# A change to a kernel

A Trainium2 kernel in raw Bass. Each change is traced through the code before it is run; then its result is given, and at the end why.

## The inputs

From the reference program:

~~~python
D_MODEL = 1024
BATCH = 1
SEQ = 256
DEPTH = 2
DEC_BATCH = 1
DEC_SEQ = 1024
PAST_LEN = 256
GRID_W = 64
N_HEADS = 16
HEAD_DIM = D_MODEL // N_HEADS
WIN_H = 8
WIN_W = 16
Q_BW = WIN_W
KEY_BW = 2 * WIN_W
CTX_QBLOCK = 128
D_FF = ((8 * D_MODEL // 3 + 255) // 256) * 256
N_BANDS = 16
PE_DIM = 1 + 2 * N_BANDS
FILT_W = 64
MOD_SHIFT = 0.05
DECAY_MIN = math.log(1e2) / 1.5
DECAY_MAX = math.log(1e2) / 0.3
N_HY = (DEPTH + 1) // 2
N_NA = DEPTH // 2
ALPHA = (2 * DEPTH) ** 0.25
BETA = (8 * DEPTH) ** -0.25
LN_EPS = 1e-5
kernel_name = "hyena_natten_deepnorm_dit_step"
_drawn_inputs = setup_inputs
def setup_inputs(seed: int = 0) -> dict:
    key = jax.random.key(seed)
    ks = iter(jax.random.split(key, 40))
    f32 = jnp.float32
    def nrm(shape, scale):
        return jax.random.normal(next(ks), shape, f32) * scale
    D = D_MODEL
    return {
        "x_prompt": nrm((BATCH, SEQ, D), 1.0),
        "x_sample": nrm((DEC_BATCH, DEC_SEQ, D), 1.0),
        "cache_k": nrm((DEC_BATCH, N_NA, N_HEADS, PAST_LEN, HEAD_DIM), 1.0),
        "cache_v": nrm((DEC_BATCH, N_NA, N_HEADS, PAST_LEN, HEAD_DIM), 1.0),
        "c": nrm((DEC_BATCH, D), 1.0),
        "c_ctx": nrm((D,), 1.0),
        "ada_w": nrm((DEPTH, D, 6 * D), 0.5 * D ** -0.5),
        "ada_b": nrm((DEPTH, 6 * D), 0.02),
        "ln1_g": 1.0 + nrm((DEPTH, D), 0.02),
        "ln1_b": nrm((DEPTH, D), 0.02),
        "ln2_g": 1.0 + nrm((DEPTH, D), 0.02),
        "ln2_b": nrm((DEPTH, D), 0.02),
        "ffn_w_in": nrm((DEPTH, D, 2 * D_FF), D ** -0.5),
        "ffn_w_out": nrm((DEPTH, D_FF, D), BETA * D_FF ** -0.5),
        "hy_w_in": nrm((N_HY, D, 3 * D), D ** -0.5),
        "hy_sconv_w": nrm((N_HY, 3, 3 * D), 3 ** -0.5),
        "hy_sconv_b": nrm((N_HY, 3 * D), 0.02),
        "hy_pe_w1": nrm((N_HY, PE_DIM, FILT_W), PE_DIM ** -0.5),
        "hy_pe_b1": nrm((N_HY, FILT_W), 0.02),
        "hy_pe_w2": nrm((N_HY, FILT_W, FILT_W), FILT_W ** -0.5),
        "hy_pe_b2": nrm((N_HY, FILT_W), 0.02),
        "hy_pe_w3": nrm((N_HY, FILT_W, 2 * D), FILT_W ** -0.5),
        "hy_sin_freq": 1.0 + nrm((N_HY, 2, FILT_W), 0.1),
        "hy_decay": jax.random.uniform(next(ks), (N_HY, 2 * D), f32, DECAY_MIN, DECAY_MAX),
        "hy_bias": nrm((N_HY, D), 1.0),
        "hy_w_out": nrm((N_HY, D, D), BETA * D ** -0.5),
        "na_w_qkv": nrm((N_NA, D, 3 * D), D ** -0.5),
        "na_rpb": nrm((N_NA, N_HEADS, 2 * WIN_H - 1, 2 * WIN_W - 1), 0.1),
        "na_w_out": nrm((N_NA, D, D), BETA * D ** -0.5),
    }
def setup_inputs(seed=0):
    import zlib
    import numpy as np
    out = dict(_drawn_inputs(seed))
    spreads = {}
    factors = {'cache_k': 8.0, 'cache_v': 7.547, 'na_rpb': 64.0}
    for name, (base, spread) in spreads.items():
        noise = np.random.default_rng([zlib.crc32(name.encode()), seed]).standard_normal(out[name].shape)
        drawn = base * np.exp(spread * noise) if base else spread * noise
        out[name] = __import__('jax').numpy.asarray(drawn.astype(out[name].dtype))
    for name, factor in factors.items():
        out[name] = (out[name] * factor).astype(out[name].dtype)
    return out
~~~

## The kernel

This version passes the check below. Parts that the changes do not touch are left out, as marked.

~~~python
import concourse.bass as bass
from concourse import mybir
from collections import namedtuple
from contextlib import ExitStack
import math
import numpy as np
F32 = mybir.dt.float32
F32R = mybir.dt.float32r
BF16 = mybir.dt.bfloat16
ALU = mybir.AluOpType
ACT = mybir.ActivationFunctionType
AX = mybir.AxisListType
# ... lines 13 to 29 left out
RPB_H, RPB_W = 23, 63
# ... lines 31 to 34 left out
E_FILT, E_IN, E_FWD, E_INV, E_OUT, E_FFN, E_QKV = 10, 24, 9, 24, 8, 6 * FC, 24
def hyena_natten_step(nc, t):
    ctx = ExitStack()
    with ctx:
        names = [0]
        def sb(name, shape, dt=F32, where=ctx):
            names[0] += 1
            return where.enter_context(nc.sbuf_tensor(f"{name}_{names[0]}", shape, dt))
        def sem(name, where=ctx):
            names[0] += 1
            if where is ctx:
                return ctx.enter_context(nc.semaphore(f"{name}_{names[0]}"))
            handle = nc.alloc_semaphore(f"{name}_{names[0]}")
            stage_sems.append(handle)
            return handle
# ... lines 50 to 88 left out
        w_loaded = [sem("w_loaded0"), sem("w_loaded1")]
        w_hi, w_split, w_used = sem("w_hi"), sem("w_split"), sem("w_used")
        def at(c, i=None, n=0):
            return c if i is None or n == 0 else i * n + c
        def load_entry(sp, c, src, i=None, n=0, width=1024):
            if c >= 2:
                sp.wait_ge(w_split, at(c - 1, i, n))
            sp.dma_start(raw[:, c % 2, 0:width], src).then_inc(w_loaded[c % 2], 16)
        def split_hi(act, c, i=None, n=0, width=1024):
            s = c % 2
            act.wait_ge(w_loaded[s], at(16 * (c // 2) + 16, i, 8 * n))
            if c >= 2:
                act.wait_ge(w_used, at(c - 1, i, n))
            act.activation(wh[:, s, 0:width], raw[:, s, 0:width], ACT.Copy).then_inc(w_hi, 1)
        def split_lo(pool, c, i=None, n=0, width=1024):
            s = c % 2
            pool.wait_ge(w_hi, at(c + 1, i, n))
            pool.tensor_tensor(wl[:, s, 0:width], raw[:, s, 0:width], wh[:, s, 0:width].bitcast(F32),
                               ALU.subtract).then_inc(w_split, 1)
# ... lines 108 to 119 left out
        def modulation(dve, done, layer, sc, sh, ln):
            m0 = layer * 48
            scale, shift = mod[:, m0 + sc * 8:m0 + sc * 8 + 8, :], mod[:, m0 + sh * 8:m0 + sh * 8 + 8, :]
            dve.tensor_scalar(aff[:, 0, :, :], scale, 1.0, None, ALU.add).then_inc(done, 1)
# ... lines 124 to 126 left out
            else:
                g = ln_p[:, ln, :].unsqueeze(2).to_broadcast([128, 8, 2])
                b = ln_p[:, ln + 1, :].unsqueeze(2).to_broadcast([128, 8, 2])
                dve.tensor_tensor(aff[:, 1, :, :], aff[:, 0, :, :], b, ALU.mult).then_inc(done, 1)
                dve.wait_ge(done, 2)
                dve.tensor_tensor(aff[:, 1, :, :], aff[:, 1, :, :], shift, ALU.add).then_inc(done, 1)
                dve.tensor_tensor(aff[:, 0, :, :], aff[:, 0, :, :], g, ALU.mult).then_inc(done, 1)
                dve.tensor_scalar(axs[:, :, :], ln_p[:, ln:ln + 2, :], ALPHA, None, ALU.mult).then_inc(done, 1)
            dve.wait_ge(done, 5)
        e0 = 0
        t_h, t_l = [x[:, :, :].rearrange("p k t -> p (k t)").rearrange("p (n d) -> p n d", n=10) for x in (a_h, a_l)]
        with stage() as st:
            ei = E_FILT
            base = (nc.sbuf_base + 31) // 32 * 32
            sb("arena_f", [128, 25600], F32, st)
            def place(name, at_byte, shape, dt=F32):
                return nc.alloc_sbuf_tensor_at(f"{name}_f", shape, dt, offset=at_byte).ap()
# ... lines 144 to 173 left out
            pt = st.enter_context(nc.psum_tensor("ps_tr", [128, 512], F32))
            pa = st.enter_context(nc.psum_tensor("ps_ad", [128, 512], F32))
            m_in, c_in, hdb_ok, mlp_mm, arg_ok, dve_s, hd_ok = [
                sem(n, st) for n in ("m_in", "c_in", "hdb_ok", "mlp_mm", "arg_ok", "dve_s", "hd_ok")]
            f_w = [sem(f"f_w{b}", st) for b in range(2)]
            g_out = [sem(f"g_out{b}", st) for b in range(4)]
            ag_in = [sem(f"ag_in{b}", st) for b in range(8)]
            x_in = [sem(f"x_in{k}", st) for k in range(KT)]
            dec_ok, pe_k, win_ok, ker_ok, pq_ok, ph_ok, pl_ok, dft, odd_ok, spec_ev, pe_c, mod_ok = [
                sem(n, st) for n in ("dec_ok", "pe_k", "win_ok", "ker_ok", "pq_ok", "ph_ok", "pl_ok", "dft", "odd_ok", "spec_ev",
                                 "pe_c", "mod_ok")]
            coef, xh_ok, xm_ok, xl_p, xl_v = [sem(n, st) for n in ("coef", "xh_ok", "xm_ok", "xl_p", "xl_v")]
            z_ok, conv, cst, s_ok, fold, tr, th_ok, tl_ok, s_out, x0_out, a_in, cb_in, cb_ok, ad_ok = [
                sem(n, st) for n in ("z_ok", "conv", "cst", "s_ok", "fold", "tr", "th_ok", "tl_ok", "s_out", "x0_out",
# ... lines 188 to 194 stand in the diff
            def gbank(g):
                return pg[1][:, g % 2 * 512:g % 2 * 512 + 512]
            def basis_part(j, hl):
                return bas[j // 5][:, j % 5, hl, :]
            def made_in(s):
# ... lines 200 to 211 left out
            def _(sp):
                for dst, src in ((feats[:, :], t["feats"]), (w1[:, :], t["pe_w1"]), (w2[:, :], t["pe_w2"]),
                                 (fcol[:, :], t["fcol"])):
                    sp.dma_start(dst, src).then_inc(m_in, 16)
                for dst, src in ((cvec[:, :, :], t["cvec"]), (negt[:, :], t["negt"]), (par[:, :], t["par"]),
                                 (ident[:, :], t["ident"])):
                    sp.dma_start(dst, src).then_inc(c_in, 16)
# ... lines 219 to 236 left out
                for s in range(40):
# ... lines 238 to 253 left out
                    if s == 20:
                        load_entry(sp, ei, wsrc(ei))
                        load_entry(sp, ei + 1, wsrc(ei + 1))
                for b in range(4):
                    sp.wait_ge(g_out[b], 320)
                sp.sem_inc(x0_out, 1)
                def load_ada(n):
                    if n >= 2:
                        sp.wait_ge(ad_ok, 2 * n - 2)
                    sp.dma_start(awr[n % 2], t["ada_t"][n, :, :].rearrange("p (a k) -> p a k", k=128)).then_inc(a_in[n % 2], 16)
                sp.wait_ge(dft, 40)
                sp.dma_start(cb[:, :, :], t["crow"]).then_inc(cb_in, 16)
                load_ada(0)
                load_ada(1)
                for i in range(4):
                    for cc in range(2):
# ... lines 270 to 285 stand in the diff
            @block.gpsimd
            def _(pool):
                pool.memset(meanw[:, :], 1.0 / D)
                pool.memset(eps[:, :], EPS)
# ... lines 290 to 315 left out
                split_lo(pool, ei)
                split_lo(pool, ei + 1)
                for k in range(0, KT, 2):
                    x_low(k)
                for i in range(4):
                    for j in range(6):
                        split_lo(pool, ei + 2 + j, i, 6)
            @block.scalar
            def _(act):
                def basis_hi(j):
# ... lines 326 to 329 left out
                    act.activation(basis_part(j, 0)[:, 0:w], raw[:, j % 2, 0:w], ACT.Copy).then_inc(w_hi, 1)
# ... lines 331 to 339 left out
                def pq_high(g):
# ... lines 341 to 345 left out
                    act.activation(pq_h[g // 10 % 2][:, g % 10, :, :], pq[:, g % 2, :, :], ACT.Copy).then_inc(ph_ok, 1)
                def odd_half(s):
# ... lines 348 to 350 left out
                    act.activation(odd[:, s % 2, :], bank(s)[:, 256:512], ACT.Copy).then_inc(odd_ok, 1)
# ... lines 352 to 369 left out
                act.activation(hdb[:, 0, :], hd2[:, 0:128], ACT.Copy).then_inc(hd_ok, 1)
                act.activation(hdb[:, 1, :], hd2[:, LS:LS + 128], ACT.Copy).then_inc(hd_ok, 1)
# ... lines 372 to 379 left out
                for s in range(40):
# ... lines 381 to 391 left out
                    if q == 3 and j < 2:
                        split_hi(act, ei + j)
# ... lines 394 to 397 left out
                def high(i, cc, r):
                    b0, b1, src = TR[r]
                    act.wait_ge(tr, 1 + i * 6 + (3 * cc + r + 1))
                    act.activation(t_h[:, b0:b1, slice(i * 256 + 128 * cc, i * 256 + 128 * cc + 128)],
                                   src[:, 0:128 * (b1 - b0)].rearrange("p (b c) -> p b c", c=128),
                                   ACT.Copy).then_inc(th_ok, 1)
                act.wait_ge(cb_in, 16)
                act.activation(cb[:, :, :], cb[:, :, :], ACT.Silu).then_inc(cb_ok, 1)
                for i in range(4):
# ... lines 407 to 415 stand in the diff
                                dst = za
                            elif role == 1:
                                act.wait_ge(x0_out, 1 + i * 32 + 16 * cc)
                                dst = zb
                            else:
                                act.wait_ge(s_out, i * 32 + (16 * cc + 16))
                                act.wait_ge(fold, i * 2 + (cc + 1))
                                dst = zb
# ... lines 424 to 430 stand in the diff
                dve.wait_ge(m_in, 64)
                for layer, (b, q) in enumerate(((0, 2), (1, 3))):
                    dve.wait_ge(mlp_mm, layer + 1)
                    dve.tensor_scalar(arg[:, :], ps_mlp[0:FILT, 0:TOK], fcol[:, b:b + 1],
                                      fcol[:, q:q + 1], ALU.add, ALU.mult).then_inc(dve_s, 1)
                    dve.wait_ge(dve_s, 5 * layer + 1)
                    dve.tensor_scalar(cyc[:, :], arg[:, :], 1.0 / (2 * math.pi), MAGIC, ALU.mult,
                                      ALU.add).then_inc(dve_s, 1)
# ... lines 439 to 441 left out
                    dve.scalar_tensor_tensor(arg[:, :], cyc[:, :], -TWO_PI_HI, arg[:, :], ALU.mult,
                                             ALU.add).then_inc(dve_s, 1)
                    dve.wait_ge(dve_s, 5 * layer + 4)
                    dve.scalar_tensor_tensor(arg[:, :], cyc[:, :], -TWO_PI_LO, arg[:, :], ALU.mult,
                                             ALU.add).then_inc(dve_s, 1)
# ... lines 447 to 451 left out
                dve.sem_inc(spec_ev, 1)
                dve.sem_inc(conv, 1)
                dve.sem_inc(tl_ok, 1)
                def generate(g):
# ... lines 456 to 458 left out
                    dve.scalar_tensor_tensor(ker, ker, 0.05, gbank(g), ALU.add, ALU.mult).then_inc(ker_ok, 1)
# ... lines 460 to 462 left out
                    dve.tensor_tensor(pq[:, g % 2, 0, :], win[:, g % 2, 0, :], win[:, g % 2, 1, :], ALU.add)
                    dve.tensor_tensor(pq[:, g % 2, 1, :], win[:, g % 2, 0, :], win[:, g % 2, 1, :],
                                      ALU.subtract).then_inc(pq_ok, 1)
                def combine(s):
# ... lines 467 to 471 left out
                    dve.tensor_tensor(gout[:, s % 4, 0, :], even, odd[:, s % 2, :], ALU.add)
                    if j % 2 == 0:
                        ins = dve.tensor_tensor(gout[:, s % 4, 1, :], even, odd[:, s % 2, :], ALU.subtract)
                    else:
                        ins = dve.scalar_tensor_tensor(gout[:, s % 4, 1, :], even, -1.0, odd[:, s % 2, :], ALU.mult, ALU.add)
                    ins.then_inc(spec_ev, 1)
                def x_low(k):
                    dve.wait_ge(xh_ok, k + 1)
                    r = xr[k // 4][:, k % 4, 1, :]
                    for p, (p0, p1) in enumerate(PARTS):
                        ins = dve.tensor_scalar(r[:, p0:p1], r[:, p0:p1], aff[:, 0, k, p:p + 1], aff[:, 1, k, p:p + 1],
                                                ALU.mult, ALU.add)
# ... lines 484 to 489 left out
                for s in range(40):
# ... lines 491 to 493 left out
                    if s == 20:
                        dve.wait_ge(pe_c, 16)
                        dve.tensor_tensor(mod[:, 0:16, :], pa[:, 0:32].rearrange("p (a b) -> p a b", b=2),
                                          adab[:, 0:16].unsqueeze(2).to_broadcast([128, 16, 2]), ALU.add).then_inc(mod_ok, 1)
# ... lines 498 to 503 left out
                def low(i, cc, r):
                    b0, b1, src = TR[r]
                    dve.wait_ge(th_ok, i * 6 + (3 * cc + r + 1))
                    cs = slice(i * 256 + 128 * cc, i * 256 + 128 * cc + 128)
                    dve.tensor_tensor(t_l[:, b0:b1, cs], src[:, 0:128 * (b1 - b0)].rearrange("p (b c) -> p b c", c=128),
                                      t_h[:, b0:b1, cs].bitcast(F32), ALU.subtract).then_inc(tl_ok, 1)
                def ada_rows(tiles):
                    for n in tiles:
                        if n == 0:
                            dve.wait_ge(cb_ok, 1)
                        dve.wait_ge(a_in[n % 2], 16 * (n // 2) + 16)
                        for q in range(2):
                            if n or q:
                                dve.wait_ge(ad_ok, 2 * n + q)
                            dve.tensor_tensor_reduce(out=junk, in0=awr[n % 2], in1=cb[:, q, :].rearrange("p (a k) -> p a k", k=128),
                                                     scale=1.0, scalar=0.0, op0=ALU.mult, op1=ALU.add,
                                                     accum_out=acc_a[:, n, q:q + 1]).then_inc(ad_ok, 1)
                for i in range(4):
                    for cc in range(2):
                        for role in range(3):
# ... lines 524 to 529 stand in the diff
                            for n, (p0, p1) in enumerate(PARTS):
                                ins = dve.scalar_tensor_tensor(z[:, p0 + 1:p1], src[:, p0:p1 - 1], w[:, 0, 0:1],
                                                               z[:, p0 + 1:p1], ALU.mult, ALU.add)
                            ins.then_inc(cst, 1)
                            dve.wait_ge(cst, i * 6 + (j + 1))
                            for n, (p0, p1) in enumerate(PARTS):
                                ins = dve.scalar_tensor_tensor(z[:, p0:p1 - 1], src[:, p0 + 1:p1], w[:, 0, 2:3],
                                                               z[:, p0:p1 - 1], ALU.mult, ALU.add)
                            ins.then_inc(conv, 1)
                            if role == 1:
                                dve.wait_ge(conv, 1 + i * 6 + (j + 1))
                                dve.tensor_tensor(zb[:, :], zb[:, :], za[:, :], ALU.mult).then_inc(s_ok, 1)
                                dve.wait_ge(s_ok, i * 2 + (cc + 1))
                                for p0, p1 in PARTS:
                                    h = (p1 - p0) // 2
                                    back = zb[:, p1 - 1:p0 + h - 1:-1]
# ... lines 546 to 558 stand in the diff
                                              adab[:, 16:40].unsqueeze(2).to_broadcast([128, 24, 2]), ALU.add)
            @block.tensor
            def _(pe):
                def early_tile(m):
                    if m == 0:
# ... lines 564 to 566 left out
                    for k in range(8):
                        last = pe.matmul(pa[:, 2 * m:2 * m + 2], w[:, k * 128:k * 128 + 128], silc[:, k, :],
# ... lines 569 to 580 left out
                def transform(s):
# ... lines 582 to 584 left out
                    if s == 30:
                        pe.sem_inc(w_used, 10)
# ... lines 587 to 621 left out
                pe.sem_inc(tr, 1)
                pe.wait_ge(spec_ev, 41)
                pe.wait_ge(mod_ok, 1)
                def transposes(r):
                    b0, b1, dst = TR[r]
                    for b in range(b0, b1):
                        last = pe.transpose(dst[:, (b - b0) * 128:(b - b0) * 128 + 128], za[:, b * 128:b * 128 + 128],
                                            ident[:, :])
                    last.then_inc(tr, 1)
                for i in range(4):
                    for cc in range(2):
# ... lines 633 to 655 stand in the diff
        w0 = e0
        with stage() as st:
            base = (nc.sbuf_base + 31) // 32 * 32
            sb("arena_c", [128, 25600], F32, st)
            def place(name, at_byte, shape, dt=F32):
                return nc.alloc_sbuf_tensor_at(f"{name}_c", shape, dt, offset=base + at_byte).ap()
            ib_h = place("ib_hi", 0, [128, 18, 512], F32R)
# ... lines 663 to 686 stand in the diff
            def _(sp):
                def load_y(n):
                    if n < E_INV:
                        src = y_d[n // 3, n % 3, :, :, :].rearrange("p f n -> p (f n)")
                        load_entry(sp, e0 + n, src[:, 0:entry_width(n)], width=entry_width(n))
# ... lines 692 to 702 stand in the diff
                        sp.wait_ge(y_out[0], 256)
                        load_y(0)
                        load_y(1)
                    for hf in range(2):
                        sp.wait_ge(y_ok, 2 * f + hf + 1)
                        for pm in range(2):
                            if f < 8:
                                dst = y_d[4 * hf:4 * hf + 4, (pm + f) % 2, :, f, :]
                            else:
                                dst = y_d[4 * hf:4 * hf + 4, 2, :, 2 * (f - 8) + pm, :]
                            sp.dma_start(dst.rearrange("c p n -> p c n"),
                                         yb[:, hf, pm, :].rearrange("p (c n) -> p c n", n=128)).then_inc(y_out[hf], 16)
                for hf in range(2):
                    sp.wait_ge(y_out[hf], 320)
                for c in range(8):
                    if c >= 2:
                        sp.wait_ge(al_ok, c - 1)
                    sp.dma_start(sx[:, c % 2, 0:TOK], s_d[c, :, :]).then_inc(sx_in[c % 2], 16)
                    sp.dma_start(sx[:, c % 2, TOK:2 * TOK], x0_d[c, :, :]).then_inc(sx_in[c % 2], 16)
                    for j in range(3):
                        load_y(3 * c + j + 2)
# ... lines 724 to 739 stand in the diff
                        split_lo(pool, e0 + n, width=entry_width(n))
            @block.scalar
            def _(act):
                for f in range(10):
                    for hf in range(2):
# ... lines 745 to 753 stand in the diff
                        split_hi(act, e0)
                split_hi(act, e0 + 1)
                for c in range(8):
                    for j in range(3):
                        n = 3 * c + j + 2
                        split_hi(act, e0 + n, width=entry_width(n))
# ... lines 760 to 766 stand in the diff
                        if j == 2:
                            act.activation(yt[:, LS:TOK], pi[c % 2][:, 1024:1280], ACT.Copy).then_inc(yp_ok, 1)
                    act.wait_ge(g_ok, c + 1)
                    act.activation(a_h[:, c, :], yt[:, :], ACT.Copy).then_inc(ah_ok, 1)
# ... lines 771 to 792 stand in the diff
                    dve.wait_ge(w_hi, e0 + 3 * c + 1)
                    dve.wait_ge(w_split, e0 + 3 * c)
                    dve.tensor_tensor(wl[:, s, :], raw[:, s, :], wh[:, s, :].bitcast(F32), ALU.subtract).then_inc(w_split, 1)
                for c in range(8):
                    sym = pi[c % 2][:, 0:512]
# ... lines 798 to 803 stand in the diff
                    dve.wait_ge(yp_ok, c + 1)
                    dve.wait_ge(sx_in[c % 2], 32 * (c // 2) + 32)
                    dve.scalar_tensor_tensor(yt[:, :], sx[:, c % 2, 0:TOK], hb_p[:, c:c + 1],
                                             yt[:, :], ALU.mult, ALU.add).then_inc(yb2, 1)
                    dve.wait_ge(yb2, c + 1)
                    dve.tensor_tensor(yt[:, :], yt[:, :], sx[:, c % 2, TOK:2 * TOK], ALU.mult).then_inc(g_ok, 1)
# ... lines 810 to 813 left out
            def _(pe):
                for f in range(9):
                    pe.wait_ge(w_split, ef0 + f + 1)
                    if f >= 2:
                        pe.wait_ge(pr_ok, 2 * f - 2)
                    if f < 8:
                        for pm in range(2):
                            first = 4 * ((pm + f) % 2)
                            last = products(pe, ef0 + f, [
# ... lines 823 to 836 stand in the diff
                        pe.wait_ge(w_split, e0 + 3 * c + j + 1)
                        if j == 0 and c < 2:
                            pe.wait_ge(pr_ok, 18 + 2 * c)
                        elif j == 0:
                            pe.wait_ge(al_ok, c - 1)
                        if j < 2:
                            use = [2 * f + (f + j) % 2 for f in range(8)]
                            last = products(pe, e0 + 3 * c + j, [
                                (f, ib_h[:, u, :], ib_l[:, u, :], out[:, 512 * j:512 * j + 512])
                                for f, u in enumerate(use)], ((0, 512),))
                        else:
                            bh = ib_h[:, 16:18, :].rearrange("p a (b n) -> p (a b) n", n=256)
                            bl = ib_l[:, 16:18, :].rearrange("p a (b n) -> p (a b) n", n=256)
                            last = products(pe, e0 + 3 * c + 2, [
                                (b, bh[:, b, :], bl[:, b, :], out[:, 1024:1280]) for b in range(4)], ((0, 256),))
                        last.then_inc(w_used, 1)
# ... lines 853 to 856 left out
        def stage_rest(layer, e0):
# ... lines 858 to 860 left out
            with stage() as st:
                base = nc.sbuf_base
                sb("arena", [128, 25344], F32, st)
                def place(name, at_byte, shape, dt=F32):
                    return nc.alloc_sbuf_tensor_at(f"{name}_l{layer}", shape, dt, offset=base + at_byte).ap()
# ... lines 866 to 884 left out
                x_in = [sem(f"x_in{k}", st) for k in range(KT)]
                xs_ok, coef1, coef2, xa_ok, y_out = [sem(n, st) for n in ("xs_ok", "coef1", "coef2", "xa_ok", "y_out")]
                silu, gated, hh_ok, hl_ok, out_mm, out_ok = [
                    sem(n, st) for n in ("silu", "gated", "hh_ok", "hl_ok", "out_mm", "out_ok")]
                cb_in, cb_ok, aw_in, ad_ok, aw_in2, ad_ok2, md_ok, md_r = [
                    sem(n, st) for n in ("cb_in", "cb_ok", "aw_in", "ad_ok", "aw_in2", "ad_ok2", "md_ok", "md_r")]
                aw_in = [aw_in, sem("aw_in1", st)]
# ... lines 892 to 895 left out
                n1, n2 = [NORM(u, e, *[sem(f"n{v}_{f}", st) for f in NORM._fields[2:]])
# ... lines 897 to 915 left out
                def _(sp):
                    src = t["x"] if layer == 0 else x_d
                    def load_x(k):
                        sp.dma_start(xt[:, k, :], src[k, :, :]).then_inc(x_in[k], 16)
                    def load_ada(n):
                        if n >= 2:
                            sp.wait_ge(ad_ok, 2 * n - 2)
                        sp.dma_start((aw, aw2)[n % 2][:, :], t["ada_t"][24 + n, :, :]).then_inc(aw_in[n % 2], 16)
# ... lines 924 to 975 left out
                def _(pe):
# ... lines 977 to 995 left out
                    def out_unit(m, ci):
# ... lines 997 to 1009 left out
                        last.then_inc(w_used if ci == 2 else n1.prod, 1)
# ... lines 1011 to 1016 left out
                    def first(j, ci):
# ... lines 1018 to 1022 left out
                        if ci == 2:
                            last.then_inc(w_used, 1)
                    def step_in(i, e, r):
# ... lines 1026 to 1035 left out
                        for j in range(2 if r is None else 0, 4):
# ... lines 1037 to 1042 left out
                            products(pe, e + j, [(k, a_h[:, k, :], a_l[:, k, :], pg[j % 2]) for k in range(KT)],
                                     CHUNKS).then_inc(w_used, 1)
                    def step_out(i, e, r):
                        pe.wait_ge(hl_ok, at(2 * i + 2, r, 4))
                        for m in range(8):
# ... lines 1048 to 1055 left out
                            last.then_inc(w_used if m % 4 == 3 else out_mm, 1)
                    rounds(step_in, step_out, pe)
                    def last_unit(m, ci):
# ... lines 1059 to 1069 left out
                        last.then_inc(w_used if ci == 2 and m % 4 == 3 else n2.prod, 1)
# ... lines 1071 to 1083 left out
                def _(act):
# ... lines 1085 to 1115 left out
                    for k in range(KT):
                        act.wait_ge(x_in[k], 16)
                        if layer == 0:
                            act.activation(xt[:, k, :], xt[:, k, :], ACT.Copy, scale=ALPHA).then_inc(xs_ok, 1)
# ... lines 1120 to 1149 left out
                    def step_in(i, e, r):
                        for k in range(2):
                            act.wait_ge(w_used, at(e + 2 * k + 1, r, 12))
# ... lines 1153 to 1157 left out
                            act.activation(hh[:, i % 2, k, :], sg[:, :], ACT.Copy).then_inc(hh_ok, 1)
# ... lines 1159 to 1190 left out
                def _(pool):
                    def add_x(ln, m, ci):
# ... lines 1193 to 1195 left out
                        if m:
# ... lines 1197 to 1200 left out
                            pool.tensor_tensor(s1[:, c0:c1], prev, xt[:, m, c0:c1], ALU.add).then_inc(ln.s1_ok, 1)
                    def low(ln, ci, ks):
                        c0, c1 = CHUNKS[ORDER[ci]]
                        for k in ks:
                            q = 8 * ci + k
                            pool.wait_ge(ln.hi, q + 1)
                            pool.wait_ge(ln.xm_ok, q + 1)
                            pool.tensor_tensor(a_l[:, k, c0:c1], xm[:, q % 2, 0:c1 - c0], a_h[:, k, c0:c1].bitcast(F32),
                                               ALU.subtract).then_inc(ln.lo, 1)
# ... lines 1210 to 1249 left out
                def _(dve):
                    def accumulate(ln, m, ci):
# ... lines 1252 to 1254 left out
                        if ln.units[n] in ln.ends:
                            dve.wait_ge(w_used, ln.ends[ln.units[n]])
# ... lines 1257 to 1259 left out
                        dve.scalar_tensor_tensor(xt[:, m, c0:c1], bank(n, c1 - c0), mod[:, tile, p:p + 1],
                                                 xt[:, m, c0:c1], ALU.mult, ALU.add).then_inc(ln.acc, 1)
                    def add_square(ln, m, ci):
# ... lines 1263 to 1265 left out
                        if m:
# ... lines 1267 to 1269 left out
                            dve.tensor_tensor(s2[:, c0:c1], s2[:, c0:c1], sq[:, a % 2, 0:c1 - c0],
                                              ALU.add).then_inc(ln.s2_ok, 1)
                    def variance(ln, ci):
# ... lines 1273 to 1276 left out
                        dve.tensor_tensor(cv[:, 0:w], cm[:, 0:w], cm[:, 0:w], ALU.mult).then_inc(ln.cst, 1)
# ... lines 1278 to 1281 left out
                    def inverse(ln, ci):
# ... lines 1283 to 1289 left out
                        dve.scalar_tensor_tensor(diag[:, 0:tiles, :], ident[:, :].unsqueeze(1).to_broadcast([128, tiles, 128]),
                                                 float(D), cr[:, 0:w:2].unsqueeze(2).to_broadcast([128, tiles, 128]),
                                                 ALU.mult, ALU.mult).then_inc(ln.dg, 1)
                    def normalise(ln, ci, k0):
# ... lines 1294 to 1301 left out
                        for k in (k0, k0 + 1):
                            dve.wait_ge(ln.xc, 8 * ci + k + 1)
                            dve.tensor_tensor(xt[:, k, c0:c1], xt[:, k, c0:c1], px[:, 512:512 + c1 - c0],
                                              ALU.mult).then_inc(ln.xn, 1)
# ... lines 1306 to 1328 left out
                    if layer == 0:
                        dve.wait_ge(ad_ok, 16)
                        dve.tensor_tensor(mod[:, 40:48, :], acc_a[:, 0:8, :],
                                          adab[:, 40:48].unsqueeze(2).to_broadcast([128, 8, 2]), ALU.add).then_inc(md_ok, 1)
# ... lines 1333 to 1350 left out
                    dve.sem_inc(out_ok, 8)
                    dve.sem_inc(ad_ok2, 1)
                    def step_in(i, e, r):
                        for k in range(2):
                            if layer == 0 and r is not None:
# ... lines 1356 to 1361 left out
                                if i == 2 and k == 1:
                                    dve.wait_ge(ad_ok2, at(21, r, 20))
                                    tiles = bass.ds(at(48, r, 10), 10)
                                    dve.tensor_tensor(mod[:, tiles, :], acc_a[:, :, :],
                                                      adab[:, tiles].unsqueeze(2).to_broadcast([128, 10, 2]),
                                                      ALU.add).then_inc(md_r, 1)
                            dve.wait_ge(w_used, at(e + 2 * k + 2, r, 12))
                            dve.wait_ge(silu, at(2 * i + k + 1, r, 4))
                            dve.tensor_tensor(sg[:, :], sg[:, :], pg[1][:, 0:TOK], ALU.mult).then_inc(gated, 1)
                    def step_out(i, e, r):
# ... lines 1372 to 1375 left out
                        for m in range(8):
                            if m % 4 == 3:
                                dve.wait_ge(w_used, at(e + m // 4 + 1, r, 12))
# ... lines 1379 to 1407 left out
        def stage_qkv(e0):
            with stage() as st:
# ... lines 1410 to 1418 left out
                c_in, z_out = [[sem(f"{n}{j}", st) for j in range(2)] for n in ("c_in", "z_out")]
                ch_ok, cl_ok, c_out, zf_ok, zh_ok, zl_ok, v_mm, vh_ok, vl_ok, vf_ok = [
                    sem(n, st) for n in ("ch_ok", "cl_ok", "c_out", "zf_ok", "zh_ok", "zl_ok", "v_mm", "vh_ok", "vl_ok", "vf_ok")]
                v_out = [sem("v_out0", st), sem("v_out1", st)]
# ... lines 1423 to 1425 left out
                def _(sp):
                    def cache_in(n):
                        if n < 2:
                            src = t["cache_kt"][8 * n:8 * n + 8, :, :].rearrange("(a h) d k -> (h d) a k", h=2)
                            dst = zf[:, n, 0:1024].rearrange("p (a k) -> p a k", k=256)
                        else:
                            src = t["cache_v"][4 * n - 8:4 * n - 4, :, :, :].rearrange("a k b d -> k a (b d)")
                            dst = zf[:, n - 2, 0:1024].rearrange("p (a k) -> p a k", k=256)
                        sp.dma_start(dst, src).then_inc(c_in[n % 2], 16)
# ... lines 1435 to 1502 left out
                def _(act):
                    act.sem_inc(z_out[0], 1)
                    act.sem_inc(z_out[1], 1)
                    for n in range(4):
                        act.wait_ge(c_in[n % 2], 16 * (n // 2) + 16)
                        act.activation(vwh[:, n, :], zf[:, n % 2, 0:1024], ACT.Copy).then_inc(ch_ok, 1)
# ... lines 1509 to 1611 left out
        with stage() as st:
# ... lines 1613 to 1629 left out
            b_in = [sem("bias_in0", st), sem("bias_in1", st)]
# ... lines 1631 to 1679 left out
            def _(sp):
# ... lines 1681 to 1689 left out
                def load_bias(pair, hh):
                    for r in range(8):
                        table = t["rpb"][pair * 2 + hh, :]
                        src = bass.AP(table.tensor, table.offset + ((r + 1) * RPB_W - 15), [[1, 16], [1, 16 * RPB_W]])
# ... lines 1694 to 1817 left out
            def _(act):
# ... lines 1819 to 1834 left out
                def out_high(i, g):
                    act.wait_ge(pv_mm, group_at(i, PV0 + g + 1))
                    dst, src = views(a_h, i, g)
# ... lines 1838 to 1896 left out
            def _(dve):
# ... lines 1898 to 1923 left out
                def out_low(i, g):
                    dve.wait_ge(oh_ok, group_at(i, g + 1))
                    dst, src = views(a_l, i, g)
# ... lines 1927 to 1957 left out
def host_layout(inputs):
# ... lines 1959 to 1972 left out
    conv = np.concatenate([g["hy_sconv_w"][0], g["hy_sconv_b"]], 0).reshape(4, 3, 8, 128)[:, [1, 2, 0]]
    conv = conv.transpose(3, 2, 1, 0).reshape(128, 96)
# ... lines 1975 to 2018 left out
    inv = []
# ... lines 2020 to 2023 left out
    inv = []
# ... lines 2025 to 2076 left out
~~~

## The check

Each version is built for the chip and then run in the instruction-level simulator with its race detector on. The run must end, and the outputs must be finite and agree with the reference within bounds. A version can fail by a data race, a semaphore race, a deadlock, NaN or inf, wrong values, a read of memory that it has not written, or a refusal by the build. The simulator fills memory that was never written with NaN and refuses most reads of bytes that still belong to an earlier tile. The race detector takes semaphore waits and drains, with what follows from them, as order. Queue order serves between TensorE's matmuls and transposes, except in the row-tile case below; on another engine it does not order a compute instruction's write after an earlier compute instruction's read, whatever the distance. It also counts as data races, when nothing orders them, two engines on one PSUM bank and 32-partition quadrant, reads included; two matmuls from different row tiles of one tiling mode into one bank and quadrant; and two Pool instructions in which different Q7 cores both read or both write the same 16 partitions, the cores being counted from each operand's start partition. A wait on an engine's compute instruction covers its earlier compute instructions. Most reads of SBUF or PSUM bytes last written under another tensor's name are refused, padding included.

## Change 1, to the kernel above

~~~diff
--- before.py
+++ after.py
@@ -188,7 +188,7 @@
                                  "a_in", "cb_in", "cb_ok", "ad_ok")]
             a_in = [a_in, sem("a_in1", st)]
             block = st.enter_context(nc.Block())
-            TR = ((0, 4, pt), (4, 8, pt), (8, 10, pa))
+            TR = ((0, 4, pt), (4, 8, pa), (8, 10, pt))
             ps_mlp = pg[1]
             def bank(s):
                 return pg[0][:, s % 3 * 512:s % 3 * 512 + 512]
@@ -270,16 +270,16 @@
                         for role in range(3):
                             j = 3 * cc + role
                             load_entry(sp, ei + 2 + j, wsrc(i * 6 + (ei + 2 + j)), i, 6)
-                            if i < 3:
-                                for n in ((2, 3), (4,), ())[role]:
-                                    if 8 * i + 4 * cc + n < 24:
-                                        load_ada(8 * i + 4 * cc + n)
+                            if i < 3 and role == 0:
+                                load_ada(8 * i + 4 * cc + 2)
+                                load_ada(8 * i + 4 * cc + 3)
                             if role == 2:
                                 sp.wait_ge(s_ok, i * 2 + (cc + 1))
                                 sp.dma_start(s_d[i * 2 + cc, :, :], zb[:, :]).then_inc(s_out, 16)
                         sp.wait_ge(conv, 1 + i * 6 + (3 * cc + 3))
                         sp.dma_start(x0_d[i * 2 + cc, :, :], zb[:, :]).then_inc(x0_out, 16)
-                        if 8 * i + 4 * cc + 5 < 24:
+                        if 8 * i + 4 * cc + 4 < 24:
+                            load_ada(8 * i + 4 * cc + 4)
                             load_ada(8 * i + 4 * cc + 5)
                 sp.wait_ge(s_out, 128)
                 sp.wait_ge(x0_out, 1 + 128)
@@ -407,9 +407,10 @@
                     for cc in range(2):
                         for role in range(3):
                             j = 3 * cc + role
-                            split_hi(act, ei + 2 + j, i, 6)
                             if role == 2:
                                 high(i, cc, 0)
+                                high(i, cc, 1)
+                            split_hi(act, ei + 2 + j, i, 6)
                             act.wait_ge(w_used, i * 6 + (ei + j + 1))
                             if role == 0:
                                 act.wait_ge(tr, 1 + i * 6 + 3 * cc)
@@ -424,7 +425,6 @@
                             tile = conv_p[:, i * 6 + j:i * 6 + j + 1, :]
                             act.activation(dst[:, :], pg[j % 2][:, 0:TOK], ACT.Identity,
                                            scale=tile[:, 0, 1:2], bias=tile[:, 0, 3:4]).then_inc(z_ok, 1)
-                        high(i, cc, 1)
                         high(i, cc, 2)
             @block.vector
             def _(dve):
@@ -524,6 +524,7 @@
                             j = 3 * cc + role
                             if role == 2:
                                 low(i, cc, 0)
+                                low(i, cc, 1)
                             z, src = (za, zb, zb)[role], pg[j % 2]
                             w = conv_p[:, i * 6 + j:i * 6 + j + 1, :]
                             dve.wait_ge(z_ok, i * 6 + (j + 1))
@@ -546,13 +547,11 @@
                                     dve.tensor_tensor(za[:, p0:p0 + h], zb[:, p0:p0 + h], back, ALU.add)
                                     ins = dve.tensor_tensor(za[:, p0 + h:p1], zb[:, p0:p0 + h], back, ALU.subtract)
                                 ins.then_inc(fold, 1)
-                            if i < 3 and role < 2:
-                                n = 8 * i + 4 * cc
-                                ada_rows(range(n, n + 2) if role == 0 else range(n + 2, n + 3))
-                        low(i, cc, 1)
+                            if i < 3 and role == 0:
+                                ada_rows(range(8 * i + 4 * cc, 8 * i + 4 * cc + 2))
                         low(i, cc, 2)
                         if i < 3:
-                            ada_rows(range(8 * i + 4 * cc + 3, 8 * i + 4 * cc + 4))
+                            ada_rows(range(8 * i + 4 * cc + 2, 8 * i + 4 * cc + 4))
                         if i == 3 and cc == 0:
                             dve.wait_ge(ad_ok, 48)
                             dve.tensor_tensor(mod[:, 16:40, :], acc_a[:, :, :],
@@ -633,23 +632,21 @@
                         for role in range(3):
                             j = 3 * cc + role
                             pe.wait_ge(w_split, i * 6 + (ei + j + 1))
-                            if j >= 2:
+                            if i * 6 + j >= 2:
                                 pe.wait_ge(conv, 1 + i * 6 + (j - 1))
-                            elif role < 2:
-                                pe.wait_ge(conv, 1 + i * 6)
                             for k in range(KT):
                                 if j == 0:
                                     x_done(pe, k)
                                 if role == 2 and k == 7:
                                     pe.wait_ge(fold, i * 2 + (cc + 1))
-                                    pe.wait_ge(tl_ok, 1 + i * 6 + (3 * cc - 1))
+                                    pe.wait_ge(tl_ok, 1 + i * 6 + 3 * cc)
                                     transposes(0)
+                                    transposes(1)
                                 last = products(pe, ei + j, [(k, xk(k, 0), xk(k, 1), pg[j % 2])], CHUNKS,
                                                 k == 0, k == KT - 1)
                                 if k == KT - 1:
                                     last.then_inc(w_used, 1)
                         pe.wait_ge(tl_ok, 1 + i * 6 + (3 * cc + 1))
-                        transposes(1)
                         transposes(2)
         e0 = E_FILT + E_IN
         ef0, e0 = e0, e0 + E_FWD
@@ -663,24 +660,23 @@
             ib_l = place("ib_lo", 36864, [128, 18, 512], F32R)
             gsl = place("g_spec", 73728, [128, 2, 2, 512])
             yb = place("y_spec", 81920, [128, 2, 2, 512])
-            pr = place("y_prod", 90112, [128, 2, 512])
-            ist = place("ib_raw", 94208, [128, 2048])
+            pr = place("y_prod", 90112, [128, 2, 2, 512])
+            ist = place("ib_raw", 98304, [128, 1024])
             sx = place("sx", 73728, [128, 2, 2 * TOK])
             yt = place("yt", 94208, [128, TOK])
             an = place("anti", 99328, [128, 512])
             pf = [st.enter_context(nc.psum_tensor(f"ps_fw{g}", [128, 2048], F32)) for g in range(2)]
             pi = pf
             g_in, y_out = [sem("g_in0", st), sem("g_in1", st)], [sem("y_out0", st), sem("y_out1", st)]
-            pr_ok, y_ok = sem("pr_ok", st), sem("y_ok", st)
+            pr_ok, y_ok, p_mm = sem("pr_ok", st), sem("y_ok", st), sem("p_mm", st)
             b_in, bh_ok, bl_ok, sx_in, an_ok, yp_ok, ya, yb2, g_ok, ah_ok, al_ok = [
                 sem(n, st) for n in ("b_in", "bh_ok", "bl_ok", "sx_in", "an_ok", "yp_ok", "ya", "yb", "g_ok", "ah_ok", "al_ok")]
             sx_in = [sx_in, sem("sx_in1", st)]
             block = st.enter_context(nc.Block())
             def piece(ib, n):
-                return ib[:, 4 * n:4 * n + (4 if n < 4 else 2), :]
-            def raw_piece(n):
-                w = 4 if n < 4 else 2
-                return ist[:, 0:512 * w].rearrange("p (a b) -> p a b", b=512)
+                return ib[:, 2 * n:2 * n + 2, :]
+            def raw_piece():
+                return ist[:, :].rearrange("p (a b) -> p a b", b=512)
             def entry_width(n):
                 return 512 if n < E_INV and n % 3 == 2 else 1024
             @block.sync
@@ -692,11 +688,11 @@
                     else:
                         load_entry(sp, e0 + n, wsrc(w0 + n - E_INV))
                 for f in range(10):
-                    if f < 5:
+                    if f < 9:
                         if f:
                             sp.wait_ge(bl_ok, f)
-                        src = t["inv"][f, :, :] if f < 4 else t["inv_p"]
-                        sp.dma_start(ist[:, 0:src.shape[1]], src).then_inc(b_in, 16)
+                        src = t["inv"][f // 2, :, 1024 * (f % 2):1024 * (f % 2) + 1024] if f < 8 else t["inv_p"]
+                        sp.dma_start(ist[:, :], src).then_inc(b_in, 16)
                     if f < 7:
                         load_entry(sp, ef0 + 2 + f, wsrc(ef0 + 2 + f))
                     if f == 8:
@@ -724,16 +720,16 @@
             @block.gpsimd
             def _(pool):
                 for f in range(10):
+                    if f < 7:
+                        split_lo(pool, ef0 + 2 + f)
+                    if f == 9:
+                        split_lo(pool, e0)
+                        split_lo(pool, e0 + 1)
                     for hf in range(2):
                         pool.wait_ge(pr_ok, 2 * f + hf + 1)
-                        pool.tensor_tensor(yb[:, hf, 0, :], yb[:, hf, 0, :], pr[:, 0, :], ALU.add)
-                        pool.tensor_tensor(yb[:, hf, 1, :], yb[:, hf, 1, :], pr[:, 1, :],
+                        pool.tensor_tensor(yb[:, hf, 0, :], yb[:, hf, 0, :], pr[:, hf, 0, :], ALU.add)
+                        pool.tensor_tensor(yb[:, hf, 1, :], yb[:, hf, 1, :], pr[:, hf, 1, :],
                                            ALU.subtract).then_inc(y_ok, 1)
-                    if f < 7:
-                        split_lo(pool, ef0 + 2 + f)
-                    if f == 7:
-                        split_lo(pool, e0)
-                split_lo(pool, e0 + 1)
                 for n in range(2, E_INV + 2):
                     if n >= E_INV or n % 3:
                         pool.wait_ge(w_split, e0 + n)
@@ -745,9 +741,9 @@
                         if f:
                             act.wait_ge(pr_ok, 2 * f + hf - 1)
                         act.dma_start(gsl[:, hf, :, :], spec[f, :, :, hf * 512:hf * 512 + 512]).then_inc(g_in[hf], 16)
-                    if f < 5:
+                    if f < 9:
                         act.wait_ge(b_in, 16 * f + 16)
-                        act.activation(piece(ib_h, f), raw_piece(f), ACT.Copy).then_inc(bh_ok, 1)
+                        act.activation(piece(ib_h, f), raw_piece(), ACT.Copy).then_inc(bh_ok, 1)
                     if f < 7:
                         split_hi(act, ef0 + 2 + f)
                     if f == 8:
@@ -760,7 +756,7 @@
                         act.wait_ge(w_used, e0 + 3 * c + j + 1)
                         if j == 1:
                             if c == 0:
-                                act.wait_ge(bl_ok, 5)
+                                act.wait_ge(bl_ok, 9)
                             else:
                                 act.wait_ge(al_ok, c)
                             act.activation(an[:, :], pi[c % 2][:, 512:1024], ACT.Copy).then_inc(an_ok, 1)
@@ -771,22 +767,25 @@
             @block.vector
             def _(dve):
                 for f in range(10):
-                    dve.wait_ge(w_used, ef0 + min(f, 8) + 1)
+                    if f == 8:
+                        dve.wait_ge(p_mm, 1)
+                    else:
+                        dve.wait_ge(w_used, ef0 + min(f, 8) + 1)
                     for hf in range(2):
                         c0, c1 = hf * 512, hf * 512 + 512
                         p, m = pf[f % 2][:, c0:c1], pf[f % 2][:, 1024 + c0:1024 + c1]
                         dve.wait_ge(g_in[hf], 16 * f + 16)
                         if f:
                             dve.wait_ge(y_out[hf], 32 * f)
-                        if f or hf:
-                            dve.wait_ge(y_ok, 2 * f + hf)
+                        if f:
+                            dve.wait_ge(y_ok, 2 * f + hf - 1)
                         dve.tensor_tensor(yb[:, hf, 0, :], p, gsl[:, hf, 0, :], ALU.mult)
-                        dve.tensor_tensor(pr[:, 0, :], m, gsl[:, hf, 1, :], ALU.mult)
+                        dve.tensor_tensor(pr[:, hf, 0, :], m, gsl[:, hf, 1, :], ALU.mult)
                         dve.tensor_tensor(yb[:, hf, 1, :], m, gsl[:, hf, 0, :], ALU.mult)
-                        dve.tensor_tensor(pr[:, 1, :], p, gsl[:, hf, 1, :], ALU.mult).then_inc(pr_ok, 1)
-                    if f < 5:
+                        dve.tensor_tensor(pr[:, hf, 1, :], p, gsl[:, hf, 1, :], ALU.mult).then_inc(pr_ok, 1)
+                    if f < 9:
                         dve.wait_ge(bh_ok, f + 1)
-                        dve.tensor_tensor(piece(ib_l, f), raw_piece(f), piece(ib_h, f).bitcast(F32),
+                        dve.tensor_tensor(piece(ib_l, f), raw_piece(), piece(ib_h, f).bitcast(F32),
                                           ALU.subtract).then_inc(bl_ok, 1)
                 def first_low(c):
                     s = (e0 + 3 * c) % 2
@@ -798,6 +797,8 @@
                     if c < 7:
                         first_low(c + 1)
                     dve.wait_ge(an_ok, c + 1)
+                    if c == 0:
+                        dve.wait_ge(y_ok, 20)
                     dve.tensor_tensor(yt[:, 0:512], sym, an[:, :], ALU.add)
                     dve.tensor_tensor(yt[:, 1023:511:-1], sym, an[:, :], ALU.subtract).then_inc(ya, 1)
                     dve.wait_ge(ya, c + 1)
@@ -823,14 +824,17 @@
                                 (4 * pm + k, t_h[:, first + k, :], t_l[:, first + k, :],
                                  pf[f % 2][:, pm * 1024:pm * 1024 + 1024]) for k in range(4)], ((0, 512), (512, 1024)))
                     else:
-                        pe.wait_ge(pr_ok, 16)
                         for ab in range(2):
+                            if ab:
+                                pe.wait_ge(pr_ok, 16)
                             for pm in range(2):
                                 last = products(pe, ef0 + 8, [
                                     (4 * ab + 2 * pm + k, t_h[:, 8 + k, :], t_l[:, 8 + k, :],
                                      pf[ab][:, pm * 1024:pm * 1024 + 1024]) for k in range(2)], ((0, 512), (512, 1024)))
+                            if ab == 0:
+                                last.then_inc(p_mm, 1)
                     last.then_inc(w_used, 1)
-                pe.wait_ge(bl_ok, 5)
+                pe.wait_ge(bl_ok, 9)
                 for c in range(8):
                     out = pi[c % 2]
                     for j in range(3):
~~~

### Trace

1. The hunks in order.
- `TR`: r=1 moves to `pa`, r=2 to `pt`.
- SP filter loop: `load_ada` calls regrouped (`awr`, `a_in`, `ad_ok`).
- ACT: `high(0)` and `high(1)` precede `split_hi` in role 2; the late `high(1)` goes.
- DVE: `low(1)` moves to role 2's start; `ada_rows` regrouped.
- PE: `conv` waits for j=0,1 change, `tl_ok` wait becomes `1+6i+3cc`, `transposes(1)` joins `transposes(0)`.
- Inverse stage: `pr` doubles, `ist` halves and moves, `p_mm` is new, pieces become 9 of 1024 columns.
- SP, Pool, ACT, DVE and PE loops follow: `bl_ok` 9, `y_ok` waits one lower, Pool splits moved, a `y_ok` 20 wait before `yt`, and PE's `pr_ok` 16 wait only before ab=1.

2. Transposes. PE at role 2, k=7 waits `fold` 2i+cc+1 and `tl_ok` 1+6i+3cc, then writes `pt` (r=0) and `pa` (r=1). With the initial increment, that `tl_ok` value means all three lows of every earlier cc are done, and each low waits its `th_ok`, so both banks are free. For i=0, cc=0 the value is 1. `pa` was read before by the `mod` add; `pe.wait_ge(mod_ok, 1)` covers that. r=2 writes `pt` after `tl_ok` 1+6i+3cc+1, which is `low(0)` of this cc, itself after `high(0)`. While PE writes `pa`, ACT and DVE read `pt`, a different bank. The tr/th/tl counts still step in order 0,1,2.

3. Could ACT deadlock, since `high(0)` and `high(1)` now precede `split_hi(ei+2+j)`? At cc=0 the entry is ei+4, which PE needs at j=4. PE's unit j=2 uses entry ei+2, split in role 0, and DVE's fold belongs to role 1. `transposes(0)` and `(1)` come before the k=7 products, so nothing there awaits this split. `split_hi` itself waits `w_used` i*6+ei+j+1, later than the transposes anyway. No cycle.

4. `za` is rewritten by ACT in role 0 after `tr` 1+6i+3cc, which covers all three transposes of the preceding half. `high(2)` follows role 2's activation and needs `transposes(2)`, which needs only `low(0)`, already queued ahead on DVE.

5. Is the weaker `conv` wait enough? For i=1, j=0 it is `conv>=6`: the initial 1 plus five units, the last being j=4, the previous user of `pg[0]`. For j=1 it is 7: unit j=5, user of `pg[1]`. For i=0, j<2 the old wait was for 1, met by the early `dve.sem_inc(conv, 1)`; `spec_ev` 41 stands before the loop. ACT's reads of each bank precede conv through `z_ok`.

6. Ada rows. SP loads 0,1, then per half n+2,n+3 in role 0 and n+4,n+5 at the end, with n=8i+4cc. The last half with i<3 has n=20: 22 and 23, then 24<24 fails; 24 loads in all. `load_ada(m)` waits `ad_ok` 2m-2, i.e. row m-2. In role 0 SP blocks on rows n and n+1, which DVE makes after that role's conv. That conv needs entry ei+2+j on ACT, whose load SP issues first. At the end SP blocks on rows n+2,n+3, which follow `low(2)`; this needs nothing from the next half's loads. `ad_ok` ends at 48, matching the i=3 wait. What `junk` overlays is in left-out lines; both new call places on DVE also held ada rows before.

7. Bytes in the inverse stage. `pr` 90112 to 98304, `ist` 98304 to 102400, arena 25600*4=102400. `sx` ends at 94208, over `pr` hf=0. `yt` 94208 to 99328 covers `pr` hf=1 and 1024 bytes of `ist`; `an` 99328 to 101376 lies in `ist`. `piece` n=8 covers 16:18 of 18. Sources are halves of 2048-column rows; `inv_p` was already the two-row (1024) piece.

8. `ist` recycling: SP f waits `bl_ok` f, which DVE raises after `bh_ok` f, hence after both readers of piece f-1. f=0..8 gives `b_in` 144, `bh_ok` 9, `bl_ok` 9, and PE waits 9.

9. `y_ok` waits: Pool's (f-1,hf) add makes `y_ok` 2(f-1)+hf+1 = 2f+hf-1, exactly DVE's wait before rewriting `pr[:,hf]` and `yb[:,hf]`. f=0 has no predecessor; f=5, hf=1 waits 10; f=9 waits 17 and 18. `y_out[hf]` 32f covers the DMA readers of `yb`.

10. Does Pool's split before its adds close a cycle? Pool f needs ACT's `split_hi(ef0+2+f)`, which needs `b_in` of f (DVE's end of f-1, and SP past y_ok 2f), and `w_used` ef0+f+1. PE unit f needs the split of Pool f-2 and `pr_ok` 2f-2. All come before f's adds. At f=9, `split_lo(e0+1)` needs ACT past its f=9 loads (`pr_ok` 17, 18 from DVE f=8) and `w_used` e0, PE unit 8. SP issued `load_y(0)` and `(1)` at f=8 after `w_split` ef0+8 and ef0+9; the latter was raised by Pool at f=6. None waits for Pool's f=9 adds.

11. PE unit 8: ab=0 writes `pf[0]`, last read at f=6, and `if f >= 2` gives `pr_ok` 14. ab=1 writes `pf[1]`, read at f=7, after 16. `p_mm` sits on ab=0's last matmul; the Trainium skill's TensorE page says matmuls complete in program order, so DVE f=8 reads finished sums, in banks PE has left. DVE f=9 waits `w_used` ef0+9. For c=0, PE rewrites `pf[0]` after `pr_ok` 18; c=1 waits 20.

12. Overlays after the loop. `sx` DMAs follow `y_out` 320 on both halves, hence `y_ok` 20. DVE's `yt[:,0:1024]` is exactly `pr` hf=1, last read by Pool's final add; `dve.wait_ge(y_ok, 20)` at c=0 covers it. ACT's `yt[:,1024:1280]` touches only `ist`, and follows ACT's `bl_ok` 9 wait at j=1, which also covers `an`.

13. Could `first_low(1)`, ahead of that wait, block it? It needs `split_hi(e0+3)`, so SP's `load_y(3)`, after `y_out` 320 and Pool's f=9 adds, which need `pr_ok` 20 from DVE's finished loop. No cycle. `w_split` increments by Pool and DVE stay chained by their waits.

14. No fault was found. The riskiest new access is `yt` over the second `pr` buffer, closed by `dve.wait_ge(y_ok, 20)`; next is DVE's early read of `pf[0]`, closed by `p_mm`. The arithmetic is unchanged, so the forecast is a pass, with residual doubt in the left-out placements.

Verdict before the run: it passes the check (chance of passing: 88 in 100).

### Result

The version passed the check. It also gave the right result on a Trainium2 chip.

## Why change 1 passed

A near version failed with a data race:

~~~text
RaceCondition: Single-core race (core 0)
WRITE(w_hi_2) without proper synchronization with prior op READ(w_hi_2) which is PE instruction #3250, but this WRITE is only synchronized with PE instructions through #3246.
Prior Instruction I-6338 :  PE Matmult out=[dt.float32@ps_fw1_set+512:[[2048, 128], [1, 512]]] in=[dt.float32r@a_lo_13_set+8704:[[10240, 128], [1, 512]], dt.float32r@w_hi_2_set+512:[[2048, 128], [1, 128]]] start_tensor_calc=False stop_tensor_calc=False tile_size=(128, 128) tile_position=(0, 0) 
[cut]
~~~

From that version to this one:

~~~diff
--- before.py
+++ after.py
@@ -768,8 +768,8 @@
             def _(dve):
                 for f in range(10):
-                    if f < 8:
-                        dve.wait_ge(w_used, ef0 + f + 1)
+                    if f == 8:
+                        dve.wait_ge(p_mm, 1)
                     else:
-                        dve.wait_ge(p_mm, f - 7)
+                        dve.wait_ge(w_used, ef0 + min(f, 8) + 1)
                     for hf in range(2):
                         c0, c1 = hf * 512, hf * 512 + 512
@@ -832,8 +832,7 @@
                                     (4 * ab + 2 * pm + k, t_h[:, 8 + k, :], t_l[:, 8 + k, :],
                                      pf[ab][:, pm * 1024:pm * 1024 + 1024]) for k in range(2)], ((0, 512), (512, 1024)))
-                            last.then_inc(p_mm, 1)
-                        pe.sem_inc(w_used, 1)
-                    if f < 8:
-                        last.then_inc(w_used, 1)
+                            if ab == 0:
+                                last.then_inc(p_mm, 1)
+                    last.then_inc(w_used, 1)
                 pe.wait_ge(bl_ok, 9)
                 for c in range(8):
~~~

The tightest place is the last forward unit, where one matmul group has two kinds of waiter. DVE at f=8 needs only `pf[0]`, so `p_mm` sits on the last ab=0 matmul. ACT must not overwrite the weights until ab=1 has read them. With ef0=34 and e0=43, entry ef0+8=42 uses slot 0. The next entry in slot 0 is e0+1=44, whose `split_hi` waits `w_used` 43. In this version the ninth forward increment is `last.then_inc(w_used, 1)`, attached to the final ab=1 matmul, so reaching 43 means all those reads are complete.

The near version raised it with `pe.sem_inc(w_used, 1)`. The PSUM page of the Trainium skill gives the deciding rule: an increment on a sequencer-only instruction can fire while earlier matmuls are in flight, while one attached to the engine instruction fires on completion. The message agrees. PE #3250 reads `w_hi_2_set+512`, which is slot 0, weight column 4*128: ab=1, pm=0, k=0, with output in `ps_fw1`. The write is ordered only through #3246. The writer is cut off; likely it is `split_hi(act, e0 + 1)`. The near version's second `p_mm` increment guarded DVE's read of `pf[1]`, not this overwrite.

The trace in hindsight. The forecast was right. Step 11 came closest: it placed `p_mm` on ab=0's last matmul, had DVE f=9 wait `w_used` ef0+9 and cited matmul order. Step 10 named the other consumer, the split of e0+1 after `w_used` e0, but only as a deadlock question. Neither step said that `w_used` is carried by the final ab=1 matmul, nor followed the reuse of slot 0 in `wh`, so the real risk was closed only in part. The pass settles step 6's doubt about `junk`, whose placement is left out, for the simulator check; the chip run gave the right result too.

To carry over. When a change splits one matmul group's completion signal between readers of its output and the reuse of its operands, check that each increment is attached to the last matmul its waiters depend on or to a later one, and not to a following `pe.sem_inc` with no covering wait or drain on PE between.
